# A change to a kernel

A Trainium2 kernel in Tile for eight cores. Each change is traced through the code before it is run; then its result is given, and at the end why.

## The inputs

From the reference program:

~~~python
D_MODEL = 1024
BATCH = 1
SEQ = 512
DEPTH = 2
GRID_W = 64
N_MEM = 256
HEAD_DIM = 64
NA_HEADS = 6
NA_KH = 8
NA_KW = 16
DIL_PAIRS = ((128, 1), (512, 4), (2048, 16))
DIL_HEADS_PER_GROUP = 2
DIL_HEADS = 6
MEM_HEADS = 4
D_A = 384
D_B = 384
D_B_OUT = 128
D_M = 256
N_BRANCH = 3
D_IN = 3 * D_A + 3 * D_B + D_M + N_BRANCH * D_MODEL
D_FF = 2816
CONV_W = 3
Q_BLOCK = 128
RMS_EPS = 1e-6
NEG_INF = -1e30
kernel_name = 'hybrid_na_dilated_mem_encoder'
_drawn_inputs = setup_float32
def setup_float32(seed: int = 0) -> dict:
    key = jax.random.key(0)
    ks = jax.random.split(key, 20)
    f32 = jnp.float32
    def nrm(k, shape, scale):
        return jax.random.normal(k, shape, f32) * scale
    def gain(k, shape):
        return 1.0 + 0.05 * jax.random.normal(k, shape, f32)
    return {
        'x': nrm(ks[0], (BATCH, SEQ, D_MODEL), 1.0),
        'mem': nrm(ks[1], (BATCH, N_MEM, D_MODEL), 1.0),
        'mem_norm_g': gain(ks[2], (D_MODEL,)),
        'g_pre_mix': gain(ks[3], (DEPTH, D_MODEL)),
        'w_in': nrm(ks[4], (DEPTH, D_MODEL, D_IN), D_MODEL ** -0.5),
        'rpb_na': nrm(ks[5], (DEPTH, NA_HEADS, 2 * NA_KH - 1, 2 * NA_KW - 1), 0.5),
        'w_mem_kv': nrm(ks[6], (DEPTH, D_MODEL, 2 * D_M), D_MODEL ** -0.5),
        'b_gate': nrm(ks[7], (DEPTH, N_BRANCH, D_MODEL), 0.1),
        'w_br_a': nrm(ks[8], (DEPTH, D_A, D_MODEL), D_A ** -0.5),
        'w_br_b': nrm(ks[9], (DEPTH, D_B_OUT, D_MODEL), D_B_OUT ** -0.5),
        'w_br_m': nrm(ks[10], (DEPTH, D_M, D_MODEL), D_M ** -0.5),
        'w_out': nrm(ks[11], (DEPTH, D_MODEL, D_MODEL), D_MODEL ** -0.5),
        'g_post_mix': gain(ks[12], (DEPTH, D_MODEL)),
        'g_pre_ffn': gain(ks[13], (DEPTH, D_MODEL)),
        'w_up': nrm(ks[14], (DEPTH, D_MODEL, 2 * D_FF), D_MODEL ** -0.5),
        'conv_w': nrm(ks[15], (DEPTH, CONV_W, 2 * D_FF), CONV_W ** -0.5),
        'conv_b': nrm(ks[16], (DEPTH, 2 * D_FF), 0.02),
        'w_down': nrm(ks[17], (DEPTH, D_FF, D_MODEL), D_FF ** -0.5),
        'g_post_ffn': gain(ks[18], (DEPTH, D_MODEL)),
    }
def setup_float32(seed=0):
    import zlib
    import numpy as np
    out = dict(_drawn_inputs(seed))
    spreads = {}
    factors = {}
    for name, (base, spread) in spreads.items():
        noise = np.random.default_rng([zlib.crc32(name.encode()), seed]).standard_normal(out[name].shape)
        drawn = base * np.exp(spread * noise) if base else spread * noise
        out[name] = __import__('jax').numpy.asarray(drawn.astype(out[name].dtype))
    for name, factor in factors.items():
        out[name] = (out[name] * factor).astype(out[name].dtype)
    return out
def setup_inputs():
    return {k: jnp.asarray(v).astype(jnp.bfloat16) for k, v in setup_float32(0).items()}
~~~

## The kernel

This version passes the check below.

~~~python
import ml_dtypes
import numpy as np
import concourse.bass as bass
from concourse import mybir
BF = mybir.dt.bfloat16
F32 = mybir.dt.float32
ACTF = mybir.ActivationFunctionType
ALU = mybir.AluOpType
D = 1024
S = 512
EPS = 1e-6
NEG = -1e30
FF = 2816
FC = 352
GROUPS = [list(range(8))]
LNEXP = "natural_log_exp_and_others"
EXPTANH = "exp_and_others"
GELU = "gelu_apprx_tanh_and_others"
def input_shard_spec():
    return {"x": (None, ("core_a", "core_b", "hbm"), None)}
def _tables():
    p = np.arange(128)
    a = (p // 64)[:, None, None]
    cq = (p % 64)[:, None, None]
    dr = np.arange(15)[None, :, None]
    ck = np.arange(64)[None, None, :]
    v = (64 * (dr - 7 - a) + ck - cq).astype(np.float32)
    dist = np.abs(v)
    mask = np.zeros((8, 128, 15, 64), np.float32)
    cs = np.clip(cq - 8, 0, 48)
    na = np.where((ck >= cs) & (ck < cs + 16), 0.0, NEG) + np.zeros_like(v)
    mask[0:3] = na
    for g, dil in enumerate((1, 4, 16)):
        ok = (dist <= 64 * dil) & (np.mod(dist, dil) == 0)
        mask[3 + g] = np.where(ok, 0.0, NEG)
    pc = np.zeros((8, 128, 8), np.float32)
    pc[0:6, :, 0] = 1.0
    pc[6:8, :, 1] = 1.0
    for g in range(3):
        for h in range(2):
            pc[3 + g, :, 2 + h] = -(2.0 ** (-8.0 * (2 * g + h + 1) / 6.0))
    pc[0:3, :, 4] = 1.0
    em = np.zeros((8, 2, 128), np.float32)
    for r in range(8):
        em[r, r // 4, (r % 2) * 64:(r % 2) * 64 + 64] = 1.0
    bf = ml_dtypes.bfloat16
    return mask.reshape(8 * 128, 960).astype(bf), pc.reshape(8 * 128, 8), em.reshape(8, 256).astype(bf)
def kernel(tc, ins, outs):
    nc = tc.nc
    mask_np, pc_np, em_np = _tables()
    mask_d = nc.inline_tensor(mask_np, name="masktab")
    pc_d = nc.inline_tensor(pc_np, name="pctab")
    em_d = nc.inline_tensor(em_np, name="emtab")
    id_d = nc.inline_tensor(np.eye(128).astype(ml_dtypes.bfloat16), name="idtab")
    from contextlib import ExitStack
    with ExitStack() as es:
        wp = es.enter_context(tc.sbuf_pool(name="wp", bufs=1))
        cp = es.enter_context(tc.sbuf_pool(name="cp", bufs=1))
        ap = es.enter_context(tc.sbuf_pool(name="ap", bufs=1))
        a2 = es.enter_context(tc.sbuf_pool(name="a2", bufs=2))
        a4 = es.enter_context(tc.sbuf_pool(name="a4", bufs=4))
        a3 = es.enter_context(tc.sbuf_pool(name="a3", bufs=3))
        dp = es.enter_context(tc.tile_pool(name="dp", bufs=1, space=bass.MemoryType.DRAM))
        pm = es.enter_context(tc.psum_pool(name="pm", bufs=4))
        pt = es.enter_context(tc.psum_pool(name="pt", bufs=2))
        pv = es.enter_context(tc.psum_pool(name="pv", bufs=1))
        pg = es.enter_context(tc.psum_pool(name="pg", bufs=1))
        def ptile(pool):
            return pool.tile([128, 512], F32, name={id(pm): "pmt", id(pt): "ptp", id(pv): "pvt", id(pg): "pgt"}[id(pool)])
        def ttile():
            return ptile(pt)[:].bitcast(BF)
        acts, tables = [], []
        def behind(ins, before, why):
            tc.add_manual_dep(ins.ins, before.ins.name, mybir.DependencyInfo(mybir.DependencyClass.NoSync, mybir.DependencyReason.DATA), reason=why)
        loads = []
        def ld(out, in_):
            d = nc.sync.dma_start(out=out, in_=in_)
            if loads:
                behind(d, loads[-1], "load order")
            loads.append(d)
            return d
        def act(*args, **kw):
            a = nc.scalar.activation(*args, **kw)
            if tables:
                behind(a, tables[-1], "table")
            acts.append(a)
            return a
        def table(name):
            t = nc.scalar.preload_act_table_set(name)
            for a in acts:
                behind(t, a, "table")
            if tables and not acts:
                behind(t, tables[-1], "table")
            acts.clear()
            tables.append(t)
        v3 = lambda t: t.rearrange("p (k t) -> p k t", t=64)
        table(LNEXP)
        x_sb = cp.tile([64, D], BF, name="x_sb")
        ld(x_sb[:], ins["x"][0, :, :])
        idb = cp.tile([128, 128], BF, name="idb")
        nc.scalar.dma_start(out=idb[:], in_=id_d[:, :])
        mem_sb = cp.tile([128, 2, D], BF, name="mem_sb")
        ld(mem_sb[:], ins["mem"][0, :, :].rearrange("(a p) d -> p a d", p=128))
        vec0 = cp.tile([24, 128], BF, name="vec0")
        nc.scalar.dma_start(out=vec0[0:16, :], in_=ins["g_pre_mix"][:, :].rearrange("l (k c) -> (l k) c", c=128))
        nc.scalar.dma_start(out=vec0[16:24, :], in_=ins["mem_norm_g"][:].rearrange("(k c) -> k c", c=128))
        vec1 = cp.tile([128, 128], BF, name="vec1")
        nc.gpsimd.memset(vec1[:], 0.0)
        vrows = {"g_post_mix": 0, "g_pre_ffn": 16, "g_post_ffn": 32}
        pid = nc.sync.partition_id()
        third = (pid * 11) // 32
        qcol = pid * 128 + third * 768
        last = (pid + 1) // 8
        L = 64 + 930 * 2 + 64
        zb = cp.tile([64, 64], BF, name="zb")
        nc.gpsimd.memset(zb[:], 0.0)
        scr = dp.tile([64, L], BF, name="scr")
        h0 = (pid % 3) * 2
        def load_rpb(l):
            src = ins["rpb_na"][l, bass.ds(h0, 2), :, :].rearrange("h a b -> (h a b)").unsqueeze(0).to_broadcast([64, 930])
            ld(scr[:, 64 + 930 * l:64 + 930 * (l + 1)], src)
            if l == 1:
                ld(scr[:, L - 64:L], zb[:])
            else:
                ld(scr[:, 0:64], zb[:])
                ld(scr[:, 994:1058], zb[:])
        wqkv, wg, wup, wbr, wout, wmkv, wdn = {}, {}, {}, {}, {}, {}, {}
        def load_qkv(l, after=None):
            t = wp.tile([128, 3, 8, 128], BF, name="wqkv")
            if after is not None:
                after(t[0:1, 0, 0, 0:1])
            for i in range(3):
                if l == 0 and i == 2:
                    break
                ld(t[:, i, :, :], ins["w_in"][l, :, bass.ds(qcol + i * 384, 128)].rearrange("(k p) c -> p k c", p=128))
            wqkv[l] = t
        def load_gates(l):
            t = wp.tile([128, 8, 384], BF, name="wg")
            for j, b in enumerate((0, 2, 1)):
                ld(t[:, :, j * 128:(j + 1) * 128], ins["w_in"][l, :, bass.ds(pid * 128 + 2560 + 1024 * b, 128)].rearrange("(k p) c -> p k c", p=128))
            wg[l] = t
        def load_mid(l, after):
            t = wp.tile([128, 6, D], BF, name="wbr")
            after(t[0:1, 0, 0:1])
            ld(t[:, 0:3, :], ins["w_br_a"][l, :, :].rearrange("(k p) c -> p k c", p=128))
            ld(t[:, 3, :], ins["w_br_b"][l, :, :])
            ld(t[:, 4:6, :], ins["w_br_m"][l, :, :].rearrange("(k p) c -> p k c", p=128))
            wbr[l] = t
            t = wp.tile([128, 8, D], BF, name="wout")
            wout[l] = t
            load_out(l, range(4 if l else 3))
        def load_out(l, js):
            for j in js:
                ld(wout[l][:, 2 * j:2 * j + 2, :], ins["w_out"][l, 256 * j:256 * j + 256, :].rearrange("(k p) c -> p k c", p=128))
        def load_ffn(l, after):
            t = wp.tile([128, 2, 8, FC], BF, name="wup")
            after(t[0:1, 0, 0, 0:1])
            for half in range(2):
                ld(t[:, half, :, :], ins["w_up"][l, :, bass.ds(pid * FC + half * FF, FC)].rearrange("(k p) c -> p k c", p=128))
            wup[l] = t
            t = wp.tile([128, 3, D], BF, name="wdn")
            for j in range(3):
                n = 128 if j < 2 else 96
                ld(t[0:n, j, :], ins["w_down"][l, bass.ds(pid * FC + 128 * j, n), :])
            wdn[l] = t
        def load_mkv(l, halves=(0, 1), after=None):
            if l not in wmkv:
                wmkv[l] = wp.tile([128, 2, 8, 128], BF, name="wmkv")
            t = wmkv[l]
            if after is not None:
                after(t[0:1, 0, 0, 0:1])
            for i in halves:
                ld(t[:, i, :, :], ins["w_mem_kv"][l, :, bass.ds(last * 128 + i * 256, 128)].rearrange("(k p) c -> p k c", p=128))
        load_qkv(0)
        load_rpb(0)
        pc = cp.tile([128, 8], F32, name="pc")
        ld(pc[:], pc_d[bass.ds(pid * 128, 128), :])
        emb = cp.tile([8, 256], BF, name="emb")
        ld(emb[:], em_d[:, :])
        base = scr[:, :]
        rp = cp.tile([128, 2, 15, 64], BF, name="rp")
        nc.gpsimd.memset(rp[:], 0.0)
        def load_rp(l):
            for h in range(2):
                off = 64 + 930 * l + 465 * h + 15
                for a in range(2):
                    skew = bass.AP(tensor=base.tensor, offset=base.offset + off, ap=[[L - 1, 64], [31, 15 - a], [1, 64]])
                    ld(rp[64 * a:64 * a + 64, h, a:15, :], skew)
        eps = cp.tile([128, 1], F32, name="eps")
        nc.vector.memset(eps[:], EPS)
        ones = cp.tile([128, 128], BF, name="ones")
        nc.vector.memset(ones[:], 1.0)
        vi = wp.tile([128, 960], mybir.dt.int32, name="wup")
        nc.gpsimd.iota(vi[:], [[1, 960]], base=-448, channel_multiplier=-1)
        def gexpand(ncols, rows, name, src):
            t = cp.tile([128, ncols, 64], BF, name=name)
            nc.vector.tensor_copy(t[:], src[:, rows:rows + ncols].unsqueeze(2).to_broadcast([128, ncols, 64]))
            return t
        gps = ttile()
        nc.tensor.transpose(gps[:, 0:24], vec0[:], idb[0:24, 0:24])
        mgv = cp.tile([128, 8], F32, name="mgv")
        nc.vector.tensor_copy(mgv[:], gps[:, 16:24])
        gx = {}
        gx["g_pre_mix", 0] = gexpand(8, 0, "gpm0", gps)
        g1 = cp.tile([128, 8], F32, name="g1")
        nc.vector.tensor_copy(g1[:], gps[:, 8:16])
        gx["g_pre_mix", 1] = cp.tile([128, 8, 64], BF, name="gpm1")
        nc.gpsimd.tensor_copy(gx["g_pre_mix", 1][:], g1[:].unsqueeze(2).to_broadcast([128, 8, 64]))
        CH = ((0, 2), (2, 5), (5, 8))
        wlast = [None]
        def warm(n, rhs, late=None, pool=pt):
            ps = ptile(pool)
            for _ in range(n):
                m = nc.tensor.matmul(ps[:, 0:rhs.shape[1]], lhsT=idb[:], rhs=rhs, start=True, stop=True, skip_group_check=True)
                if late is not None:
                    behind(m, late, "idle work")
                wlast[0] = m
        def gather(make_h, nwarm=18):
            ev, hs = [], []
            for c, (a, b) in enumerate(CH):
                h = a2.tile([128, (b - a) * 64], BF, name=f"h{c}")
                make_h(a, b, h)
                hs.append(h)
                ev.append(ap.tile([128, b - a, 512], BF, name=f"ev{c}"))
            with tc.collective(replica_groups=GROUPS, shared_outs=[e[:] for e in ev], sems=3) as cc:
                incs = [cc.remote_dma_broadcast_einops(e[:], v3(h[:]), remote_sem=sem, repeat="R p k t -> S p k (R t)") for e, h, sem in zip(ev, hs, cc.sems)]
                for e, inc, sem in zip(ev, incs, cc.sems):
                    cc.wait_inc(sem, inc, acquire=[e[:]])
            def after(region):
                behind(nc.gpsimd.tensor_copy(region, hs[2][0:1, 0:1]), cc.triggers[-1], "load window")
            trig.append(cc.triggers[-1])
            warm(nwarm, hs[0][:, 0:128])
            first_h.append(hs[0])
            def block(k):
                c = next(c for c, (a, b) in enumerate(CH) if a <= k < b)
                return ev[c][:, k - CH[c][0], :]
            return block, after
        sx = cp.tile([64, 1], F32, name="sx")
        junk = cp.tile([64, D], BF, name="junk")
        act(junk[:], x_sb[:], ACTF.Square, accum_out=sx[:])
        act(sx[:], sx[:], ACTF.Ln, bias=eps[0:64, :], scale=1.0 / D)
        xexp = act(sx[:], sx[:], ACTF.Exp, scale=-0.5)
        xs = cp.tile([64, D], BF, name="xs")
        nc.vector.tensor_scalar(xs[:], x_sb[:], sx[:], None, op0=ALU.mult)
        xps = ttile()
        for k in range(8):
            xlast = nc.tensor.transpose(xps[:, k * 64:(k + 1) * 64], xs[:, k * 128:(k + 1) * 128], idb[0:64, 0:64])
        warm(7, idb[:], xlast, pm)
        def h_first(a, b, h):
            nc.vector.tensor_tensor(v3(h[:]), v3(xps[:, a * 64:b * 64]), gx["g_pre_mix", 0][:, a:b, :], op=ALU.mult)
        first_h, trig = [], []
        hx, after = gather(h_first, 22)
        hs0 = first_h[0]
        mask = cp.tile([128, 960], BF, name="mask")
        load_mkv(0, (0,), after)
        ld(mask[:], mask_d[bass.ds(pid * 128, 128), :])
        load_rp(0)
        load_mkv(0, (1,))
        ld(wqkv[0][:, 2, :, :], ins["w_in"][0, :, bass.ds(qcol + 768, 128)].rearrange("(k p) c -> p k c", p=128))
        load_gates(0)
        memT = cp.tile([128, 8, 256], BF, name="memT")
        mn = wp.tile([128, 2, D], BF, name="wout")
        ms = cp.tile([128, 2], F32, name="ms")
        for a in range(2):
            mj = wp.tile([128, D], BF, name="wbr")
            behind(act(mj[:], mem_sb[:, a, :], ACTF.Square, accum_out=ms[:, a:a + 1]), xexp, "x first")
        act(ms[:], ms[:], ACTF.Ln, bias=eps[:], scale=1.0 / D)
        mexp = act(ms[:], ms[:], ACTF.Exp, scale=-0.5)
        issued = [trig[0]]
        def lda(out, in_):
            d = nc.gpsimd.dma_start(out=out, in_=in_)
            behind(d, issued[-1], "after the exchange")
            issued.append(d)
        pida = nc.gpsimd.partition_id()
        bg = cp.tile([6, 128], BF, name="bg")
        lda(out=bg[:], in_=ins["b_gate"][:, :, :].rearrange("l j c -> (l j) c")[:, bass.ds(pida * 128, 128)])
        for nm in ("g_post_mix", "g_pre_ffn", "g_post_ffn"):
            lda(out=vec1[vrows[nm]:vrows[nm] + 16, :], in_=ins[nm][:, :].rearrange("l (k c) -> (l k) c", c=128))
        cw = ins["conv_w"][:, :, :].rearrange("l t (h c) -> (l t h) c", h=2)
        cb = ins["conv_b"][:, :].rearrange("l (h c) -> (l h) c", h=2)
        for k in range(3):
            n = 128 if k < 2 else 96
            lda(out=vec1[78 + 12 * k:90 + 12 * k, 0:n], in_=cw[:, bass.ds(pida * FC + 128 * k, n)])
            lda(out=vec1[114 + 4 * k:118 + 4 * k, 0:n], in_=cb[:, bass.ds(pida * FC + 128 * k, n)])
        first = [None]
        def chain(ins_):
            if first[0] is not None:
                behind(ins_, first[0], "first products")
            first[0] = ins_
            return ins_
        top = [None]
        def topped(ins_):
            if top[0] is not None:
                behind(ins_, top[0], "first products")
            top[0] = ins_
            return ins_
        def project(l, qk, part, wrap):
            for i in ((1, 0) if part == CH[-1] else (0, 1)):
                for k in range(*part):
                    wrap(nc.tensor.matmul(qk[i][:], lhsT=wqkv[l][:, i, k, :], rhs=hx(k), start=(k == 0), stop=(k == 7)))
        bias = cp.tile([128, 2, 960], F32, name="bias")
        alb = cp.tile([128, 2, 960], F32, name="alb")
        dist = wp.tile([128, 960], F32, name="wdn")
        topped(nc.vector.scalar_tensor_tensor(dist[:], vi[:], -1.0, vi[:], op0=ALU.mult, op1=ALU.max))
        qk0 = [ptile(pm), ptile(pm)]
        for a in range(2):
            nc.vector.tensor_scalar(mn[:, a, :], mem_sb[:, a, :], ms[:, a:a + 1], None, op0=ALU.mult)
        project(0, qk0, CH[0], chain)
        for a in range(2):
            mp = ttile()
            for k in range(8):
                chain(nc.tensor.transpose(mp[:, k * 128:(k + 1) * 128], mn[:, a, k * 128:(k + 1) * 128], idb[:]))
            topped(nc.vector.tensor_tensor(memT[:, :, a * 128:(a + 1) * 128], mp[:].rearrange("p (k t) -> p k t", t=128),
                                           mgv[:].unsqueeze(2).to_broadcast([128, 8, 128]), op=ALU.mult))
        project(0, qk0, CH[1], chain)
        slope = lambda h: pc[:, 2 + h:3 + h]
        topped(nc.vector.scalar_tensor_tensor(alb[:, 0, :], dist[:], slope(0), mask[:], op0=ALU.mult, op1=ALU.add))
        topped(nc.vector.scalar_tensor_tensor(alb[:, 1, 0:480], dist[:, 0:480], slope(1), mask[:, 0:480], op0=ALU.mult, op1=ALU.add))
        nc.gpsimd.tensor_scalar(alb[:, 1, 480:960], dist[:, 480:960], slope(1), None, op0=ALU.mult)
        nc.gpsimd.tensor_tensor(alb[:, 1, 480:960], alb[:, 1, 480:960], mask[:, 480:960], op=ALU.add)
        xT = cp.tile([128, 512], F32, name="xT")
        xps2 = ttile()
        for k in range(8):
            chain(nc.tensor.transpose(xps2[:, k * 64:(k + 1) * 64], x_sb[:, k * 128:(k + 1) * 128], idb[0:64, 0:64]))
        table(EXPTANH)
        act(xT[:], xps2[:, 0:512], ACTF.Copy)
        project(0, qk0, CH[2], chain)
        xg = ap.tile([128, 512], BF, name="xg")
        twos = cp.tile([128, 128], BF, name="twos")
        nc.vector.memset(twos[:], 2.0)
        kTm, vm = {}, {}
        def mem_k(l, late):
            kTm[l] = cp.tile([128, 2, 256], BF, name="kTm")
            ps = ptile(pt)
            for k in range(8):
                m = nc.tensor.matmul(ps[:, 0:256], lhsT=wmkv[l][:, 0, k, :], rhs=memT[:, k, :], start=(k == 0), stop=(k == 7))
                behind(m, late, "memory after the projections")
            act(kTm[l][:], ps[:, 0:256].unsqueeze(1).to_broadcast([128, 2, 256]), ACTF.Copy, scale=pc[:, 1:2])
        def mem_v(l, wrap):
            ps = ptile(pt)
            for a in range(2):
                for k in range(8):
                    wrap(nc.tensor.matmul(ps[:, a * 128:(a + 1) * 128], lhsT=memT[:, k, a * 128:(a + 1) * 128], rhs=wmkv[l][:, 1, k, :], start=(k == 0), stop=(k == 7)))
            def copy():
                vm[l] = cp.tile([128, 2, 256], BF, name="vm")
                return act(vm[l][:], ps[:, 0:256].unsqueeze(1).to_broadcast([128, 2, 256]), ACTF.Copy, scale=pc[:, 1:2])
            return copy
        def make_bias(l, h, wrap):
            wrap(nc.vector.scalar_tensor_tensor(bias[:, h, :], rp[:, h, :, :].rearrange("p a b -> p (a b)"), pc[:, 4:5], alb[:, h, :], op0=ALU.mult, op1=ALU.add))
        def bc(t, n):
            return t[:].unsqueeze(1).to_broadcast([128, n, 64])
        slast, hlast = [None], [None]
        def col_sum(pool, lhsT, blocks):
            ss = ptile(pool)
            parts = [(q, i) for q in blocks for i in range(q.shape[1] // 64)]
            for n, (q, i) in enumerate(parts):
                slast[0] = nc.tensor.matmul(ss[:, 0:64], lhsT=lhsT[:], rhs=q[:, i * 64:(i + 1) * 64], start=(n == 0), stop=(n == len(parts) - 1))
            return ss[:, 0:64]
        def rstd(ss):
            ln = a2.tile([128, 64], F32, name="ln")
            act(ln[:], ss, ACTF.Ln, bias=eps[:], scale=1.0 / D)
            rs = a2.tile([128, 64], F32, name="rs")
            act(rs[:], ln[:], ACTF.Exp, scale=-0.5)
            return rs
        flat = lambda t: t[:].rearrange("p k t -> p (k t)")
        def norms(ys, post, pre, cpool, idle=None):
            w = 512 // len(ys)
            yg = ap.tile([128, 512], BF, name="yg")
            u = ap.tile([128, 512], BF, name="u")
            sq1, sq2, xy = [], [], []
            for c, y in enumerate(ys):
                s = slice(c * w, (c + 1) * w)
                sq = ap.tile([128, w], BF, name=f"sq{w}_{c}")
                act(sq[:], y, ACTF.Square)
                sq1.append(sq)
                nc.vector.tensor_tensor(yg[:, s], y, flat(gx[post])[:, s], op=ALU.mult)
                sq = ap.tile([128, w], BF, name=f"sg{w}_{c}")
                act(sq[:], yg[:, s], ACTF.Square)
                sq2.append(sq)
                q = ap.tile([128, w], BF, name=f"xy{w}_{c}")
                (nc.vector if c == len(ys) - 1 else nc.gpsimd).tensor_tensor(q[:], xT[:, s], yg[:, s], op=ALU.mult)
                xy.append(q)
            rs = rstd(col_sum(pv, ones, sq1))
            sc, sb = col_sum(cpool, ones, sq2), col_sum(pg, twos, xy)
            copy = idle() if idle else warm(16, yg[:, 384:512], slast[0])
            for c in range(2):
                s = slice(c * 256, (c + 1) * 256)
                nc.vector.tensor_tensor(u[:, s], yg[:, s], flat(gx[pre])[:, s], op=ALU.mult)
            ss = a2.tile([128, 64], F32, name="sxx")
            p1 = a2.tile([128, 64], F32, name="p1")
            half = [slice(c * 256, (c + 1) * 256) for c in range(2)]
            scaled = lambda s: nc.vector.tensor_tensor(v3(u[:, s]), v3(u[:, s]), bc(rs, 4), op=ALU.mult)
            ops = [scaled(half[0])]
            ops.append(nc.vector.tensor_tensor(p1[:], sc, rs[:], op=ALU.mult))
            ops.append(nc.vector.tensor_tensor(p1[:], p1[:], sb, op=ALU.add))
            ops.append(nc.vector.tensor_tensor(p1[:], p1[:], rs[:], op=ALU.mult))
            ops.append(nc.vector.tensor_tensor(ss[:], p1[:], sxx[0][:], op=ALU.add))
            ops.append(nc.vector.tensor_scalar(ss[:], ss[:], 0.0, None, op0=ALU.max))
            sxx[0] = ss
            rs2 = rstd(ss[:])
            if idle:
                rexp = acts[-1]
                behind(copy(), rexp, "after the norm")
            ops.append(scaled(half[1]))
            ops += [nc.vector.tensor_tensor(u[:, s], u[:, s], xg[:, s], op=ALU.add) for s in half]
            for a, b in zip(ops, ops[1:]):
                behind(b, a, "the sums between")
            def make_h(a, b, h):
                hlast[0] = nc.vector.tensor_tensor(v3(h[:]), v3(u[:, a * 64:b * 64]), bc(rs2, b - a), op=ALU.mult)
            def update(nxt):
                t = ap.tile([128, 512], BF, name="t")
                nc.gpsimd.tensor_tensor(v3(t[:]), v3(yg[:]), bc(rs, 8), op=ALU.mult)
                nc.gpsimd.tensor_tensor(xT[:], xT[:], t[:], op=ALU.add)
                if nxt is not None:
                    nc.gpsimd.tensor_tensor(xg[:], xT[:], flat(gx[nxt]), op=ALU.mult)
            return make_h, update
        def last_norm(ys, post, out):
            w = 512 // len(ys)
            yg = ap.tile([128, 512], BF, name="yg")
            sqs = []
            for c, y in enumerate(ys):
                s = slice(c * w, (c + 1) * w)
                sq = ap.tile([128, w], BF, name=f"sq{w}_{c}")
                act(sq[:], y, ACTF.Square)
                sqs.append(sq)
                nc.vector.tensor_tensor(yg[:, s], y, flat(gx[post])[:, s], op=ALU.mult)
            rs = rstd(col_sum(pv, ones, sqs))
            t = ap.tile([128, 512], BF, name="t")
            for c in range(4):
                s = slice(c * 128, (c + 1) * 128)
                nc.vector.tensor_tensor(v3(t[:, s]), v3(yg[:, s]), bc(rs, 2), op=ALU.mult)
                nc.vector.tensor_tensor(out[:, s], xT[:, s], t[:, s], op=ALU.add)
        vec = cp.tile([128, 128], F32, name="vec")
        hb = cp.tile([128, 6], F32, name="hb")
        sxx = []
        def set_up(queue):
            vps = ttile()
            queue("pe", nc.tensor.transpose(vps[:, 0:128], vec1[:], idb[:]))
            queue("dve", nc.vector.tensor_copy(vec[:], vps[:, 0:128]))
            for nm in ("g_post_mix", "g_pre_ffn", "g_post_ffn"):
                for l in range(2):
                    gx[nm, l] = cp.tile([128, 8, 64], BF, name=f"{nm}{l}")
                    nc.gpsimd.tensor_copy(gx[nm, l][:], vec[:, vrows[nm] + 8 * l:vrows[nm] + 8 * l + 8].unsqueeze(2).to_broadcast([128, 8, 64]))
            nc.gpsimd.tensor_tensor(xg[:], xT[:], flat(gx["g_pre_ffn", 0]), op=ALU.mult)
            sqx = ap.tile([128, 512], BF, name="yg")
            act(sqx[:], xT[:], ACTF.Square)
            sx0 = a2.tile([128, 64], F32, name="sxx")
            sp = ptile(pt)
            for k in range(8):
                queue("pe", nc.tensor.matmul(sp[:, 0:64], lhsT=ones[:], rhs=sqx[:, k * 64:(k + 1) * 64], start=(k == 0), stop=(k == 7)))
            queue("dve", nc.vector.tensor_copy(sx0[:], sp[:, 0:64]))
            sxx.append(sx0)
        for l in range(2):
            if l == 1:
                hx, after = gather(make_h, 4)
                mem_k(1, wlast[0])
                for h in range(2):
                    make_bias(1, h, lambda ins_: behind(ins_, hlast[0], "bias in the exchange"))
                update(("g_pre_ffn", 1))
                load_mid(1, after)
                table(EXPTANH)
            if l == 0:
                ps_q, ps_k = qk0
                ps_v = ptile(pm)
                mem_k(0, first[0])
                load_rpb(1)
                load_mid(0, lambda r: None)
            else:
                ps_q, ps_k, ps_v = ptile(pm), ptile(pm), ptile(pm)
                for part in CH:
                    project(1, (ps_q, ps_k), part, lambda ins_: ins_)
            qT = ap.tile([128, 512], BF, name="qT")
            act(qT[:], ps_q[:], ACTF.Copy, scale=0.125)
            kT = ap.tile([128, 512], BF, name="kT")
            kT_ = nc.vector.scalar_tensor_tensor(kT[:], ps_k[:], pc[:, 0:1], kTm[l][:].rearrange("p a b -> p (a b)"), op0=ALU.mult, op1=ALU.add)
            if l == 0:
                topped(kT_)
                make_bias(0, 0, topped)
            order = {"pe": None, "dve": top[0] if l == 0 else None}
            def queue(eng, ins_):
                if order[eng] is not None:
                    behind(ins_, order[eng], "attention order")
                order[eng] = ins_
            def pe(*args, **kw):
                queue("pe", nc.tensor.matmul(*args, **kw))
            def values(js):
                for j in js:
                    for k in range(8):
                        pe(ps_v[:, j * 128:(j + 1) * 128], lhsT=hx(k)[:, 128 * j:128 * j + 128], rhs=wqkv[l][:, 2, k, :], start=(k == 0), stop=(k == 7))
            negm = ap.tile([128, 4, 2], F32, name="negm")
            den = ap.tile([128, 4, 2], F32, name="den")
            rden = ap.tile([128, 4, 2], F32, name="rden")
            o_ps = ptile(pv)
            mds = ap.tile([8, 512], BF, name="mds")
            oT = ap.tile([128, 512], BF, name="oT")
            gs = ap.tile([128, 8, 2, 64], BF, name="gs")
            gs2 = ap.tile([128, 8, 64], BF, name="gs2")
            md = ap.tile([128, 4, 8], BF, name="md")
            S_, P_, T_ = {}, {}, {}
            def scores(t):
                for h in range(2):
                    hp = slice(64 * h, 64 * h + 64)
                    S_[t, h] = ptile(pm)
                    pe(S_[t, h][:], lhsT=qT[hp, t * 128:(t + 1) * 128], rhs=kT[hp, :], start=True, stop=True)
            def expo(t, h):
                sc = a3.tile([128, 512], F32, name="sc")
                b0 = (7 - 2 * t) * 64
                queue("dve", nc.vector.tensor_tensor_reduce(sc[:], S_[t, h][:], bias[:, h, b0:b0 + 512], scale=-1.0, scalar=3.0e38, op0=ALU.add, op1=ALU.min, accum_out=negm[:, t, h:h + 1]))
                P_[t, h] = a4.tile([128, 512], BF, name="pr")
                act(P_[t, h][:], sc[:], ACTF.Exp, bias=negm[:, t, h:h + 1], scale=-1.0, accum_out=den[:, t, h:h + 1])
            def share(t, h):
                pr = P_[t, h]
                queue("dve", nc.vector.reciprocal(rden[:, t, h:h + 1], den[:, t, h:h + 1]))
                queue("dve", nc.vector.tensor_scalar(pr[:], pr[:], rden[:, t, h:h + 1], None, op0=ALU.mult))
            def turn(t):
                for h in range(2):
                    T_[t, h] = ttile()
                    for k in range(4):
                        queue("pe", nc.tensor.transpose(T_[t, h][:, k * 128:(k + 1) * 128], P_[t, h][:, k * 128:(k + 1) * 128], idb[:]))
            def turned(t):
                for h in range(2):
                    pT = a4.tile([128, 512], BF, name="pT")
                    if h == 0:
                        queue("dve", nc.vector.tensor_copy(pT[:], T_[t, h][:, 0:512]))
                    else:
                        act(pT[:], T_[t, h][:, 0:512], ACTF.Copy)
                    T_[t, h] = pT
            def apply(t):
                for h in range(2):
                    hp = slice(64 * h, 64 * h + 64)
                    for k in range(4):
                        pe(o_ps[hp, t * 128:(t + 1) * 128], lhsT=vS[:, k, hp], rhs=T_[t, h][:, k * 128:(k + 1) * 128], start=(k == 0), stop=(k == 3), skip_group_check=True)
            def gate_products():
                for j in range(3):
                    ps = ptile(pg)
                    for k in range(8):
                        pe(ps[:], lhsT=wg[l][:, k, j * 128:(j + 1) * 128], rhs=hx(k), start=(k == 0), stop=(k == 7))
                        if k == 7:
                            ge = a2.tile([128, 512], F32, name="ge")
                            act(ge[:], ps[:], ACTF.Tanh, bias=hb[:, 3 * l + (0, 2, 1)[j]:3 * l + (0, 2, 1)[j] + 1], scale=0.5)
                            nc.gpsimd.tensor_scalar(gs[:, :, j, :] if j < 2 else gs2[:], v3(ge[:]), 0.5, 0.5, op0=ALU.mult, op1=ALU.add)
                        yield
            products = gate_products()
            def gates(n):
                for _ in range(n):
                    next(products, None)
            def stats():
                for i, (src, sgn) in enumerate(((negm, -1.0), (den, 1.0))):
                    hi = md[:, :, 4 * i:4 * i + 2]
                    queue("dve", nc.vector.tensor_scalar(hi, src[:], sgn, None, op0=ALU.mult))
                    queue("dve", nc.vector.scalar_tensor_tensor(md[:, :, 4 * i + 2:4 * i + 4], src[:], sgn, hi, op0=ALU.mult, op1=ALU.subtract))
            if l:
                values((0, 1))
            scores(0)
            if l == 0:
                bps = ttile()
                queue("pe", nc.tensor.transpose(bps[:, 0:6], bg[:], idb[0:6, 0:6]))
                warm(20, hx(0)[:, 0:128], order["pe"])
            expo(0, 0)
            if l == 0:
                make_bias(0, 1, lambda ins_: queue("dve", ins_))
                queue("dve", nc.vector.tensor_scalar(hb[:], bps[:, 0:6], 0.5, None, op0=ALU.mult))
            expo(0, 1)
            share(0, 0)
            share(0, 1)
            if l == 0:
                scores(1)
                mem_v(0, lambda m: queue("pe", m))()
                values((0, 1))
            values((2, 3))
            vS = ap.tile([128, 4, 128], BF, name="vS")
            slots = iter((0, 4, 4, 4, 4, 4) if l == 0 else (4, 4, 0, 4, 4, 4))
            gates(next(slots))
            if l:
                scores(1)
            expo(1, 0)
            expo(1, 1)
            share(1, 0)
            queue("dve", nc.vector.scalar_tensor_tensor(vS[:].rearrange("p a b -> p (a b)"), ps_v[:], pc[:, 0:1], vm[l][:].rearrange("p a b -> p (a b)"), op0=ALU.mult, op1=ALU.add))
            scores(2)
            gates(next(slots))
            turn(0)
            turned(0)
            expo(2, 0)
            share(1, 1)
            scores(3)
            apply(0)
            if l == 0:
                set_up(queue)
            expo(2, 1)
            share(2, 0)
            gates(next(slots))
            turn(1)
            turned(1)
            expo(3, 0)
            share(2, 1)
            gates(next(slots))
            apply(1)
            expo(3, 1)
            share(3, 0)
            turn(2)
            turned(2)
            share(3, 1)
            stats()
            gates(next(slots))
            apply(2)
            gr = ap.tile([128, 8, 2, 64], BF, name="gr")
            gr2 = ap.tile([128, 8, 64], BF, name="gr2")
            mr = ap.tile([8, 8, 64], BF, name="mr")
            orv = ap.tile([128, 8, 64], BF, name="orv")
            send = dict(rearrange="R p S f -> S p R f")
            with tc.collective(replica_groups=GROUPS, shared_outs=[gr[:], gr2[:], mr[:], orv[:]], sems=4) as cc:
                i0 = cc.remote_dma_broadcast_einops(gr[:].rearrange("p r j t -> p r (j t)"), gs[:].rearrange("p r j t -> p r (j t)"), remote_sem=cc.sems[0], **send)
                turn(3)
                turned(3)
                mp = ttile()
                for t in range(4):
                    queue("pe", nc.tensor.transpose(mp[0:8, t * 128:(t + 1) * 128], md[:, t, :], idb[:]))
                queue("dve", nc.vector.tensor_copy(mds[:], mp[0:8, 0:512]))
                i1 = cc.remote_dma_broadcast_einops(mr[:], mds[:].rearrange("p (s t) -> p s t", t=64), remote_sem=cc.sems[1], **send)
                queue("dve", nc.vector.tensor_copy(oT[:, 0:384], o_ps[:, 0:384]))
                gates(next(slots))
                apply(3)
                queue("dve", nc.vector.tensor_copy(oT[:, 384:512], o_ps[:, 384:512]))
                i2 = cc.remote_dma_broadcast_einops(orv[:], oT[:].rearrange("p (s t) -> p s t", t=64), remote_sem=cc.sems[2], **send)
                cc.wait_inc(cc.sems[1], i1, acquire=[mr[:]])
                mdp = ptile(pt)
                for i in range(2):
                    pe(mdp[:, i * 192:(i + 1) * 192], lhsT=emb[:, i * 128:(i + 1) * 128], rhs=mr[:, 3:6, :], start=True, stop=True)
                gates(24)
                i3 = cc.remote_dma_broadcast_einops(gr2[:], gs2[:], remote_sem=cc.sems[3], **send)
                cc.wait_inc(cc.sems[0], i0, acquire=[gr[:]])
                cc.wait_inc(cc.sems[2], i2, acquire=[orv[:]])
                cc.wait_inc(cc.sems[3], i3, acquire=[gr2[:]])
            def after_o(region):
                behind(nc.gpsimd.tensor_copy(region, gs2[0:1, 7, 0:1]), cc.triggers[-1], "load window")
            if l == 0:
                after_o(wout[0][0:1, 6, 0:1])
                load_out(0, (3,))
            load_ffn(l, after_o)
            dv = lambda ins_: queue("dve", ins_)
            mx = ap.tile([128, 64], F32, name="mx")
            dv(nc.vector.tensor_reduce(mx[:], mdp[:, 0:192].rearrange("p (g t) -> p t g", t=64), axis=mybir.AxisListType.X, op=ALU.max))
            ew = ap.tile([128, 3, 64], F32, name="ew")
            dv(nc.vector.tensor_tensor(ew[:], v3(mdp[:, 0:192]), bc(mx, 3), op=ALU.subtract))
            act(ew[:], ew[:], ACTF.Exp)
            dv(nc.vector.tensor_tensor(ew[:], ew[:], v3(mdp[:, 192:384]), op=ALU.mult))
            sw = ap.tile([128, 64], F32, name="sw")
            dv(nc.vector.tensor_tensor(sw[:], ew[:, 0, :], ew[:, 1, :], op=ALU.add))
            ob = ap.tile([128, 3, 64], F32, name="ob")
            dv(nc.vector.tensor_tensor(ob[:], ew[:], orv[:, 3:6, :], op=ALU.mult))
            dv(nc.vector.tensor_tensor(sw[:], sw[:], ew[:, 2, :], op=ALU.add))
            dv(nc.vector.tensor_tensor(ob[:, 0, :], ob[:, 0, :], ob[:, 1, :], op=ALU.add))
            dv(nc.vector.reciprocal(sw[:], sw[:]))
            dv(nc.vector.tensor_tensor(ob[:, 0, :], ob[:, 0, :], ob[:, 2, :], op=ALU.add))
            od = ap.tile([128, 64], BF, name="od")
            dv(nc.vector.tensor_tensor(od[:], ob[:, 0, :], sw[:], op=ALU.mult))
            srcs = {0: [(k, orv[:, k, :]) for k in range(3)], 2: [(4, orv[:, 6, :]), (5, orv[:, 7, :])], 1: [(3, od[:])]}
            mg = ap.tile([128, 512], BF, name="mg")
            brp = {b: ptile(pm) for b in (0, 2, 1)}
            ms_ = {}
            def branch(b):
                for i, (kt, r) in enumerate(srcs[b]):
                    for n in range(8):
                        pe(brp[b][:, n * 64:(n + 1) * 64], lhsT=wbr[l][:, kt, n * 128:(n + 1) * 128], rhs=r,
                           start=(i == 0 and n == 0), stop=(i == len(srcs[b]) - 1), skip_group_check=True)
            for b in (0, 2):
                branch(b)
                ms_[b] = ap.tile([128, 512], BF, name=f"m{b}")
                act(ms_[b][:], brp[b][:], ACTF.Copy)
            table(LNEXP)
            idle = orv[:, 0:2, :].rearrange("p r t -> p (r t)")
            warm(10, idle, order["pe"])
            branch(1)
            warm(30, idle, order["pe"])
            for b in (0, 2):
                dv(nc.vector.tensor_tensor(v3(ms_[b][:]), v3(ms_[b][:]), gr[:, :, b // 2, :], op=ALU.mult))
            dv(nc.vector.tensor_tensor(mg[:], ms_[0][:], ms_[2][:], op=ALU.add))
            for c in range(2):
                s = slice(c * 256, (c + 1) * 256)
                dv(nc.vector.tensor_tensor(v3(ms_[0][:, s]), v3(brp[1][:, s]), gr2[:, 4 * c:4 * c + 4, :], op=ALU.mult))
                dv(nc.vector.tensor_tensor(mg[:, s], mg[:, s], ms_[0][:, s], op=ALU.add))
            ys = [ptile(pm), ptile(pt)]
            for ks, ns in ((range(4), range(8)), (range(4, 8), range(4)), (range(4, 8), range(4, 8))):
                for k in ks:
                    for n in ns:
                        nc.tensor.matmul(ys[n // 4][:, n % 4 * 64:(n % 4 + 1) * 64], lhsT=wout[l][:, k, n * 128:(n + 1) * 128], rhs=mg[:, k * 64:(k + 1) * 64],
                                         start=(k == 0 and n % 4 == 0), stop=(k == 7), skip_group_check=True)
            make_h, update = norms([y[:, 0:256] for y in ys], ("g_post_mix", l), ("g_pre_ffn", l), pm)
            hx, after = gather(make_h)
            update(("g_pre_mix", 1) if l == 0 else None)
            table(GELU)
            if l == 0:
                after(rp[0:1, 0, 0, 0:1])
                load_rp(1)
                load_mkv(1)
                load_qkv(1)
                load_gates(1)
            fs = []
            for j in range(3):
                n = 128 if j < 2 else 96
                us = [a2.tile([128, 512], F32, name=f"u{half}") for half in range(2)]
                ga = a2.tile([128, 512], BF, name="ga")
                f = ap.tile([128, 512], BF, name=f"f{j}")
                for a0, b0 in ((0, 512),) if j < 2 else ((0, 256), (256, 512)):
                    a, b = max(a0 - 1, 0), min(b0 + 1, 512)
                    pss = [ptile(pm)[:, 0:b - a] for _ in range(2)]
                    for ks, half in [(r, half) for r in CH for half in range(2)] if j == 0 else [((0, 8), half) for half in range(2)]:
                        for k in range(*ks):
                            nc.tensor.matmul(pss[half][0:n, :], lhsT=wup[l][:, half, k, j * 128:j * 128 + n], rhs=hx(k)[:, a:b], start=(k == 0), stop=(k == 7))
                    for half in range(2):
                        ps, u = pss[half], us[half]
                        wc = [78 + 12 * j + (l * 3 + tap) * 2 + half for tap in range(3)]
                        bcol = 114 + 4 * j + l * 2 + half
                        act(u[0:n, a0:b0], ps[0:n, a0 - a:b0 - a], ACTF.Identity, bias=vec[0:n, bcol:bcol + 1], scale=vec[0:n, wc[1]:wc[1] + 1])
                        lo, hi = max(a0, 1), min(b0, 511)
                        nc.vector.scalar_tensor_tensor(u[0:n, lo:b0], ps[0:n, lo - 1 - a:b0 - 1 - a], vec[0:n, wc[0]:wc[0] + 1], u[0:n, lo:b0], op0=ALU.mult, op1=ALU.add)
                        if j < 2 and half == 1:
                            tap = ap.tile([128, 512], BF, name="tap")
                            act(tap[:, 0:511], ps[:, 1:512], ACTF.Copy, scale=vec[:, wc[2]:wc[2] + 1])
                            nc.gpsimd.tensor_tensor(u[:, 0:511], u[:, 0:511], tap[:, 0:511], op=ALU.add)
                        else:
                            nc.vector.scalar_tensor_tensor(u[0:n, a0:hi], ps[0:n, a0 + 1 - a:hi + 1 - a], vec[0:n, wc[2]:wc[2] + 1], u[0:n, a0:hi], op0=ALU.mult, op1=ALU.add)
                    act(ga[0:n, a0:b0], us[0][0:n, a0:b0], ACTF.Gelu_apprx_tanh)
                    (nc.vector if j == 2 else nc.gpsimd).tensor_tensor(f[0:n, a0:b0], ga[0:n, a0:b0], us[1][0:n, a0:b0], op=ALU.mult)
                fs.append(f)
            table(LNEXP)
            dps = [None] * 8
            dlast = [None]
            def down(m, js):
                for j in js:
                    n = 128 if j < 2 else 96
                    d = nc.tensor.matmul(dps[m][:], lhsT=wdn[l][0:n, j, m * 128:(m + 1) * 128], rhs=fs[j][0:n, :], start=(j == 0), stop=(j == 2))
                    if dlast[0] is not None:
                        behind(d, dlast[0], "order of the parts")
                    dlast[0] = d
            rv = [ap.tile([128, 8, 128], BF, name=f"rv{c}") for c in range(4)]
            pa = [ap.tile([128, 8, 2, 64], BF, name=f"pa{c}") for c in range(4)]
            with tc.collective(replica_groups=GROUPS, shared_outs=[r[:] for r in rv], sems=4) as cc:
                incs = []
                pools = (pt, pt, pv, pg, pm, pm, pm, pm)
                def send_part(m):
                    down(m, (2,))
                    c, i = m // 2, m % 2
                    src = v3(dps[m][:])
                    if i == 0:
                        nc.vector.tensor_copy(pa[c][:, :, i, :], src)
                    else:
                        act(pa[c][:, :, i, :], src, ACTF.Copy)
                        incs.append(cc.remote_dma_broadcast_einops(rv[c][:], pa[c][:].rearrange("p s n t -> p s (n t)"), remote_sem=cc.sems[c], rearrange="R p S f -> S p R f"))
                def start(m, js=(0, 1)):
                    if 0 in js:
                        dps[m] = ptile(pools[m])
                    down(m, js)
                for j in range(2):
                    for m in range(6):
                        start(m, (j,))
                for m in range(8):
                    send_part(m)
                    if m in (1, 3):
                        start(6 + m // 2)
                for c in range(4):
                    cc.wait_inc(cc.sems[c], incs[c], acquire=[rv[c][:]])
            yb = []
            for c in range(4):
                ps = ptile(pm)
                for r in range(8):
                    nc.tensor.matmul(ps[:, 0:128], lhsT=idb[:], rhs=rv[c][:, r, :], start=(r == 0), stop=(r == 7))
                yb.append(ps[:, 0:128])
            if l == 0:
                make_h, update = norms(yb, ("g_post_ffn", 0), ("g_pre_mix", 1), pt, lambda: mem_v(1, lambda m: behind(m, slast[0], "memory after the sums")))
            else:
                xo = ap.tile([128, 512], BF, name="xo")
                last_norm(yb, ("g_post_ffn", 1), xo)
        oall = [wp.tile([64, 8, 256], BF, name=nm) for nm in ("wout", "wbr", "wup", "wg")]
        ow = []
        for q in range(4):
            ps = ttile()
            for k in range(2):
                nc.tensor.transpose(ps[0:64, k * 128:(k + 1) * 128], xo[:, (q * 2 + k) * 64:(q * 2 + k + 1) * 64], idb[:])
            o = ap.tile([64, 256], BF, name=f"ow{q}")
            if q % 2:
                act(o[:], ps[0:64, 0:256], ACTF.Copy)
            else:
                nc.vector.tensor_copy(o[:], ps[0:64, 0:256])
            ow.append(o)
        with tc.collective(replica_groups=GROUPS, shared_outs=[o[:] for o in oall], sems=4) as cc:
            incs = [cc.remote_dma_broadcast_einops(oall[q][:], ow[q][:], remote_sem=cc.sems[q], repeat="R p f -> S p R f") for q in range(4)]
            for q in range(4):
                cc.wait_inc(cc.sems[q], incs[q], acquire=[oall[q][:]])
        for q in range(4):
            ld(outs[0][0, :, q * 256:(q + 1) * 256].rearrange("(r t) d -> t r d", t=64), oall[q][:])
~~~

## The check

Each version is built for the chip and then run in the instruction-level simulator with its race detector on. The run must end, and the outputs must be finite and agree with the reference within bounds. A version can fail by a data race, a semaphore race, a deadlock, NaN or inf, wrong values, a read of memory that it has not written, or a refusal by the build. The simulator fills memory that was never written with NaN and refuses most reads of bytes that still belong to an earlier tile. Tile gives a tile its slot at its first write; tiles of one tag take their slots in the order in which the code first writes them, while other ready work may be reordered; a deadlock over slots is found when the kernel is built. The race detector takes semaphore waits and drains, with what follows from them, as order. Queue order serves between TensorE's matmuls and transposes, except in the row-tile case below; on another engine it does not order a compute instruction's write after an earlier compute instruction's read, whatever the distance. It also counts as data races, when nothing orders them, two engines on one PSUM bank and 32-partition quadrant, reads included; two matmuls from different row tiles of one tiling mode into one bank and quadrant; and two Pool instructions in which different Q7 cores both read or both write the same 16 partitions, the cores being counted from each operand's start partition. A wait on an engine's compute instruction covers its earlier compute instructions. Most reads of SBUF or PSUM bytes last written under another tensor's name are refused, padding included.

## Change 1, to the kernel above

~~~diff
--- before.py
+++ after.py
@@ -2,6 +2,8 @@
 import numpy as np
 import concourse.bass as bass
 from concourse import mybir
+from concourse.kernels.custom_comms.operand import get_peer_info
+from concourse.libnrt import PhysicalAddress, logical_to_physical_core_id
 BF = mybir.dt.bfloat16
 F32 = mybir.dt.float32
 ACTF = mybir.ActivationFunctionType
@@ -18,6 +20,13 @@
 GELU = "gelu_apprx_tanh_and_others"
 def input_shard_spec():
     return {"x": (None, ("core_a", "core_b", "hbm"), None)}
+def _place(logical, arm):
+    return PhysicalAddress.from_phys(logical_to_physical_core_id(logical, arm.node_id_4), node_id=arm.node_id_4)
+def _send(src, dst, arm):
+    return get_peer_info(_place(src, arm), _place(dst, arm))
+def _route(logical, arm):
+    me = logical % 8
+    return me, _send(logical, logical - me, arm) if me else None
 def _tables():
     p = np.arange(128)
     a = (p // 64)[:, None, None]
@@ -785,8 +794,17 @@
                 nc.vector.tensor_copy(o[:], ps[0:64, 0:256])
             ow.append(o)
         with tc.collective(replica_groups=GROUPS, shared_outs=[o[:] for o in oall], sems=4) as cc:
-            incs = [cc.remote_dma_broadcast_einops(oall[q][:], ow[q][:], remote_sem=cc.sems[q], repeat="R p f -> S p R f") for q in range(4)]
-            for q in range(4):
-                cc.wait_inc(cc.sems[q], incs[q], acquire=[oall[q][:]])
+            for arm in tc.SwitchCoreId([mybir.EngineType.Pool], n=256):
+                me, to = _route(arm.logical, arm)
+                if me:
+                    for q in range(4):
+                        cc.remote_dma(oall[q][:, me, :], ow[q][:], remote_sem=cc.sems[q], pid=to.peer_pid, routing_id=to.peer_routing_id, dma_engine_mask=to.peer_dma_mask)
+                else:
+                    cc.wait_entry_barrier(synchronizes=[o[:] for o in oall])
+                    inc = sum(bin(_send(arm.logical + r, arm.logical, arm).peer_dma_mask).count("1") for r in range(1, 8))
+                    for q in range(4):
+                        cc.wait_inc(cc.sems[q], inc, acquire=[oall[q][:]])
         for q in range(4):
-            ld(outs[0][0, :, q * 256:(q + 1) * 256].rearrange("(r t) d -> t r d", t=64), oall[q][:])
+            ld(outs[0][0, 0:64, q * 256:(q + 1) * 256], ow[q][:])
+        for q in range(4):
+            ld(outs[0][0, 64:512, q * 256:(q + 1) * 256].rearrange("(r t) d -> t r d", t=64), oall[q][:, 1:8, :])
~~~

### Trace

1. The hunks, in order.
   - Imports: `get_peer_info`, `PhysicalAddress` and `logical_to_physical_core_id`. No buffer is touched.
   - Helpers `_place`, `_send`, `_route`: host arithmetic. `_route` gives `me = logical % 8` and, for nonzero `me`, the peer information towards core `logical - me`.
   - The final collective: four `remote_dma_broadcast_einops` and four waits on every core become a `tc.SwitchCoreId` over Pool with 256 arms. It touches `oall[0..3]` (tags `wout`, `wbr`, `wup`, `wg`), `ow[0..3]` and `cc.sems[0..3]`.
   - The stores: output rows 0:64 now come from `ow[q]`, and rows 64:512 from `oall[q][:, 1:8, :]`.

2. Helpers, by hand. Logical 0 gives `(0, None)`. Logical 3 gives `me = 3` and a route from 3 to 0. Logical 7 gives `me = 7` and a route from 7 to 0. The conditional expression binds as `(me, (_send(...) if me else None))`, because a comma is weaker than `if/else`, so the unpacking `me, to = _route(...)` always receives two values. With n=256, arm 250 gives `me = 2` and leader 248. Only the arm of the running core is taken. How the imported functions are defined is not printed.

3. Senders' indices. On core 3 the line `cc.remote_dma(oall[q][:, me, :], ow[q][:], ...)` names `oall[q][:, 3, :]`, shape [64, 256], against a source `ow[q]` of [64, 256]. The shapes agree. Core 1 fills slot 1 of the leader and core 7 fills slot 7, so no two senders share bytes. Slot 0 of the leader is filled by nobody. Does the leader read it? The store takes `oall[q][:, 1:8, :]`, and the leader's own 64 rows come from `ow[q]`. That suspicion closes for the leader.

4. Leader's semaphores. For each q, `inc` sums the bit counts of seven senders' `peer_dma_mask`, taken from the same `_send(src, leader)` that each sender passes as `dma_engine_mask`. With m bits per sender the wait asks for 7m on `cc.sems[q]`. Each q has its own semaphore, so a later quarter cannot make up the count of an earlier one. The Trainium skill's DMA page says that only the full count shows that the data has landed, since the engines finish independently; a wait for the full sum fits this. How many increments one engine posts for a remote DMA is in unprinted builder code.

5. Entry barrier. Can a sender overwrite the leader's `wout`, `wbr`, `wup` or `wg` slot while its weights are still being read? The leader writes `cc.wait_entry_barrier(synchronizes=[o[:] for o in oall])`. The senders' half of that barrier lies inside `cc.remote_dma` or the collective's entry, which the printed lines do not show. In time, every core's last partial sums follow the leader's use of these weights: `wg`, `wbr` and `wout` end before the FFN, and each core needs the leader's `pa` parts before its last norm. Those parts come after the leader's `wup` products. The weights are therefore finished with by data dependence, whatever the barrier does.

6. Sources. `ow[q]` is written by `nc.vector.tensor_copy` for even q and by `act` for odd q, four separate tiles `ow0`..`ow3`. They are read by the remote DMA on senders and by `ld(outs[0][0, 0:64, ...], ow[q][:])` everywhere. Two reads do not conflict, and nothing writes `ow` later. The store's shapes are [64, 256] on both sides, and both operands are DMA-legal SBUF and DRAM.

7. The stores lie outside the switch: `for q in range(4): ld(outs[0][0, 64:512, ...].rearrange("(r t) d -> t r d", t=64), oall[q][:, 1:8, :])`. The shape is [64, 7, 256] against 448 rows as r=7, t=64, which agrees. The loop has no condition on the core, so all eight cores issue it. Who writes `oall[q][:, 1:8, :]` on core 0? Senders 1 to 7, behind the waits. Who writes it on core 3? Every sender's route ends at `logical - me`, which is core 0. Core 3's own `remote_dma` names its `oall[q][:, 3, :]` only as an address at the peer. No `memset` or copy writes `oall`, and the removed `repeat="R p f -> S p R f"` broadcast was the only writer on that core.

8. What those bytes hold on core 3. `oall[0]` takes the `wout` slot: 8*256*2 = 4096 bytes on partitions 0..63, inside the 8*1024*2 = 16384 bytes of layer 1's `w_out` tile. `oall[1]` lies over `wbr` (6*1024*2 = 12288 bytes), `oall[2]` over `wup` (2*8*352*2 = 11264) and `oall[3]` over `wg` (8*384*2 = 6144). Slots 1..7 span bytes 512 to 4096, covered in every case by weights written under the earlier tile. These are bytes last written under another tensor's name, so the store's read is one that the check refuses. It is not NaN, because the weights filled the bytes.

9. Does a wait or an acquire on a non-leader hand the bytes over? In the arm `if me:` there is no `wait_inc` and no `acquire`; those sit only under `else`. Listing `oall` in `shared_outs` orders access to the slots, but it puts no data into a non-leader's memory. The suspicion stays open on cores 1 to 7 and leads to the failing read.

10. Remaining consequence. Were the read permitted, core 3 would store its own tokens 192..255 into rows 0:64 and weights into rows 64:512. Whether only core 0's output is compared is not printed; it would matter only for wrong values, since the read itself comes earlier. Neighbours on the SP queue: the eight `ld` calls are chained by `behind`, and their destinations are disjoint.

11. Weighing. The leader's path holds together: seven slots, matching counts, slot 0 taken from `ow`. Index and source checks close as well. What is certain on every schedule is that seven cores execute an unconditional read of `oall[q][:, 1:8, :]`, which nothing has written there and which still holds layer 1 weights. The forecast is a refused read at the first such store. The remaining doubt is whether the simulator applies that refusal to a collective's shared output on non-leader cores.

Verdict before the run: it reads memory that it has not written, or goes out of bounds (chance of passing: 20 in 100).

### Result

The version read memory that it had not written, or went out of bounds.

~~~text
concourse.bass_interp.WorkerFailure: Worker process crashed during simulation: 2 (exit code 1), 5 (exit code 1), 6 (exit code 1), 8 (exit code 1)
Worker 2 raised RuntimeError: Attempt to read data for sbuf tensor wout_2247 (id: 294) accessed memory that's potentially conflicting with
- wout_1390 (line 158, id: 189)
(The other workers' errors are in this exception's `raised`, and on stderr.)
~~~

## Why change 1 failed

Another version passed the same check. Against the failing version:

~~~diff
--- before.py
+++ after.py
@@ -705,6 +705,10 @@
                 load_mkv(1)
                 load_qkv(1)
                 load_gates(1)
+            else:
+                oall = [wp.tile([64, 8, 256], BF, name=nm) for nm in ("wout", "wbr", "wqkv", "wg")]
+                for o in oall:
+                    nc.gpsimd.memset(o[:, 1:8, :], 0.0)
             fs = []
             for j in range(3):
                 n = 128 if j < 2 else 96
@@ -781,7 +785,6 @@
             else:
                 xo = ap.tile([128, 512], BF, name="xo")
                 last_norm(yb, ("g_post_ffn", 1), xo)
-        oall = [wp.tile([64, 8, 256], BF, name=nm) for nm in ("wout", "wbr", "wup", "wg")]
         ow = []
         for q in range(4):
             ps = ttile()
~~~

The old broadcast, `repeat="R p f -> S p R f"`, filled `oall` on every core. After the change the senders' only push, `cc.remote_dma(oall[q][:, me, :], ow[q][:], ...)`, goes to core `logical - me`, the group's first. The store `ld(outs[0][0, 64:512, ...], oall[q][:, 1:8, :])` stands after the switch, so the other seven cores issue it too. There `oall[0]` has taken the `wout` slot, whose bytes were last written as layer 1's `w_out` tile. The message says so: reading `wout_2247` meets bytes of `wout_1390`. The message names the tensors and not the instruction, but that store for q=0 is the only printed line that reads `oall[0]`.

The rule, that most reads of bytes last written under another tile's name are refused, comes from the check's text; the message shows that this store's read is one of them.

In the repair, `nc.gpsimd.memset(o[:, 1:8, :], 0.0)` writes slots 1 to 7 under the new name on every core, and `oall` is created earlier, before the layer 1 FFN products, with the tag `wqkv` in place of `wup`, which those products still read. This makes the read legal but sends no data: the seven cores then store zeros in rows 64:512, so their output is still not the result.

On a chip the read would not fault; those cores would store leftover weights in their own `outs`. Whether anyone uses those copies is not printed.

The trace in hindsight. The forecast was right. Steps 7 and 8 decided it: the unconditional store, and the `wout` slot last written by layer 1's weights. Recounted: 4096 bytes for `oall[0]`, slots 1 to 7 from byte 512, inside 16384, 12288, 11264 and 6144 bytes; all hold. Step 9's doubt, and step 11's whether the refusal applies to a shared output on non-leaders, are settled by the message. Step 9 read the absence of `acquire` in the sender arms correctly, though an access after the join waits for the largest count over the arms, to which the join pads the others; neither the wait nor the padding writes `oall`. Steps 4 and 5 rested on unprinted builder code for the increments and for the senders' half of the barrier. Step 10's wrong contents on seven cores remain in the passing version as zeros.

To carry over. When an all-core broadcast becomes a gather to one core, check every later read of the gathered buffer that stays outside the core switch: on the other cores, name who writes those bytes under that tile's name.
